# Row-sum kernel: bulk input loads moved from the SP queue to the GpSimd queue, with their buffer-reuse waits

A Trainium2 kernel in Tile, reviewed for correctness before it was run.

## The reference

~~~python
import numpy as np
def setup_inputs():
    batch, seq, dim = 32, 512, 1024
    return {
        "x": np.random.randn(batch, seq, dim).astype(np.float32),
    }
def reference(x: np.ndarray) -> np.ndarray:
    return np.sum(x, axis=-1).astype(np.float32)
import numpy as _np_drawn
_drawn = setup_inputs
def setup_inputs():
    _np_drawn.random.seed(184264718)
    return _drawn()
~~~

## The kernel before

This version passed the check below.

~~~python
from contextlib import ExitStack
import concourse.bass as bass
import concourse.tile as tile
from concourse import mybir
from concourse._compat import with_exitstack
def issue_first_load_at_entry(nc):
    main, *rest = nc.main_func.blocks
    SP = mybir.EngineType.SP
    for block in rest:
        insts = list(block.instructions)
        at = next(
            (k for k, i in enumerate(insts) if isinstance(i, mybir.InstDMACopy) and i.engine == SP),
            None,
        )
        if at is None:
            continue
        load = insts.pop(at)
        assert not load.sync_info.on_wait
        block.instructions = insts
        entry = list(main.instructions)
        k = next(k for k, i in enumerate(entry) if isinstance(i, mybir.InstDrain) and i.engine == SP)
        main.instructions = entry[:k] + [load] + entry[k:]
        return
@with_exitstack
def kernel_body(
    ctx: ExitStack,
    tc: tile.TileContext,
    x: bass.AP,
    out: bass.AP,
):
    nc = tc.nc
    nc.at_finalize(issue_first_load_at_entry)
    tc.close()
    tc.compile()
    fp32 = mybir.dt.float32
    P = 128
    batch, seq, dim = x.shape
    rows = batch * seq
    J = rows // P
    BIG = 16
    x_r = x.flatten_outer_dims()
    out_r = out.rearrange("b s -> (b s)")
    ONE = BIG
    TWO = J - ONE
    def region(first, n):
        lo, hi = first * P, (first + n) * P
        return (
            x_r[lo:hi, :].rearrange("(p j) d -> p j d", j=n),
            out_r[lo:hi].rearrange("(p j) -> p j", j=n),
        )
    x_a, out_a = region(0, ONE)
    x_b, out_b = region(ONE, TWO)
    def rows_from(j, n):
        if j < ONE:
            return x_a[:, j : j + n, :]
        return x_b[:, j - ONE : j - ONE + n, :]
    last = J // BIG - 1
    tail = last * BIG
    FIRST = 7
    c, width = 536, 488
    bufs = [
        ctx.enter_context(nc.sbuf_tensor(f"rows_{k}", [P, BIG * dim + 4], fp32))
        for k in range(3)
    ]
    sums = ctx.enter_context(nc.sbuf_tensor("sums", [P, J], fp32))
    unread = [
        ctx.enter_context(nc.psum_tensor(f"unread_{k}", [P, dim], fp32)) for k in range(4)
    ]
    def semaphore(name):
        return ctx.enter_context(nc.semaphore(name=name))
    def block_of(t, a, n):
        return t[:, a * dim : (a + n) * dim].rearrange("p (n d) -> p n d", d=dim)
    def load(dst, src, k):
        sem = semaphore(f"load_{k}")
        nc.sync.dma_start(out=dst, in_=src).then_inc(sem, 16)
        return sem
    summed = semaphore("summed")
    def vec(j, block):
        n = block.shape[1]
        return nc.vector.tensor_reduce(
            out=sums[:, j : j + n],
            in_=block,
            axis=mybir.AxisListType.X,
            op=mybir.AluOpType.add,
        )
    def halves(dst, src):
        n = src.shape[-1] // 2
        return nc.vector.tensor_tensor_reduce(
            out=src[:, :n],
            in0=src[:, :n],
            in1=src[:, n:],
            scale=1.0,
            scalar=0.0,
            op0=mybir.AluOpType.add,
            op1=mybir.AluOpType.add,
            accum_out=dst,
        )
    acts = semaphore("acts")
    n_acts = 0
    def act(j, src, landed=None):
        nonlocal n_acts
        if landed is not None:
            nc.scalar.wait_ge(landed, 16)
        if n_acts >= len(unread):
            nc.scalar.wait_ge(acts, n_acts - len(unread) + 1)
        nc.scalar.activation(
            out=unread[n_acts % len(unread)][:, :],
            in_=src,
            func=mybir.ActivationFunctionType.Copy,
            accum_out=sums[:, j : j + 1],
        ).then_inc(acts, 1)
        n_acts += 1
    t = bufs[0]
    block = block_of(t, 0, FIRST)
    landed = load(block, rows_from(tail, FIRST), "first")
    loads = [(landed, tail, block)]
    for g in range(last):
        t = bufs[(1 + g) % 3]
        if g > 0:
            nc.sync.wait_ge(summed, max(1, g - 1))
        block = block_of(t, 0, BIG)
        loads.append((load(block, rows_from(g * BIG, BIG), g), g * BIG, block))
    a = BIG - 1
    t = bufs[(1 + last) % 3]
    whole = t[:, a * dim + c : BIG * dim + 2]
    part = t[:, a * dim : a * dim + c]
    nc.vector.memset(whole[:, width + 1 :], 0.0)
    for landed, j, block in loads[:-1]:
        nc.vector.wait_ge(landed, 16)
        vec(j, block).then_inc(summed, 1)
    nc.sync.wait_ge(summed, last - 1)
    six = load(block_of(t, FIRST, 6), rows_from(tail + FIRST, 6), "six")
    two = load(block_of(t, FIRST + 6, 2), rows_from(tail + FIRST + 6, 2), "two")
    j = tail + a
    row = rows_from(j, 1)[:, 0, :]
    left = load(part, row[:, :c], "left")
    right = load(whole[:, 1 : width + 1], row[:, c:], "right")
    paired = semaphore("paired")
    pieces = (loads[-1] + (7,), (six, tail + FIRST, block_of(t, FIRST, 6), 2),
              (two, tail + FIRST + 6, block_of(t, FIRST + 6, 2), 1))
    for k, (landed, first, block, n_act) in enumerate(pieces):
        n = block.shape[1]
        nc.vector.wait_ge(landed, 16)
        for q in range(n - n_act):
            op = halves(sums[:, first + q : first + q + 1], block[:, q, :])
            if q == n - n_act - 1:
                op.then_inc(paired, 1)
        for q in range(n - n_act, n):
            act(first + q, block[:, q, :], landed if q == n - n_act else None)
    early = semaphore("early")
    nc.scalar.wait_ge(acts, 7)
    nc.scalar.wait_ge(paired, 1)
    nc.scalar.wait_ge(two, 16)
    nc.scalar.dma_start(out=out_b[:, : TWO - BIG], in_=sums[:, ONE : J - BIG]).then_inc(early, 16)
    nc.scalar.dma_start(out=out_a, in_=sums[:, :ONE]).then_inc(early, 16)
    nc.scalar.wait_ge(early, 32)
    carried = semaphore("carried")
    nc.vector.wait_ge(left, 16)
    halves(whole[:, :1], part).then_inc(carried, 1)
    nc.vector.wait_ge(right, 16)
    nc.vector.wait_ge(carried, 1)
    halves(sums[:, j : j + 1], whole).then_inc(paired, 1)
    stored = semaphore("stored")
    nc.sync.wait_ge(paired, len(pieces) + 1)
    nc.sync.wait_ge(acts, n_acts)
    nc.sync.dma_start(out=out_b[:, TWO - BIG :], in_=sums[:, J - BIG :]).then_inc(stored, 16)
    nc.sync.wait_ge(stored, 16)
_INS = ['x']
_OUTS = [((32, 512), 'float32')]
def kernel(**inputs):
    import numpy as _np
    import concourse.bacc as _bacc
    import concourse.tile as _tile
    from concourse import mybir as _mybir
    from concourse.bass_utils import run_bass_kernel_spmd as _run
    nc = _bacc.Bacc("TRN2", target_bir_lowering=False, num_devices=1)
    arrays, args = {}, []
    for name in _INS:
        a = _np.ascontiguousarray(inputs[name])
        if a.dtype.kind in "iu":
            a = a.astype(_np.int64)
        arrays[f"in_{name}_dram"] = a
        args.append(nc.dram_tensor(f"in_{name}_dram", a.shape, _mybir.dt.from_np(a.dtype), kind="ExternalInput").ap())
    for i, (shape, dtype) in enumerate(_OUTS):
        dt = _mybir.dt.from_np(_np.dtype(dtype))
        args.append(nc.dram_tensor(f"out_{i}_dram", shape, dt, kind="ExternalOutput").ap())
    with _tile.TileContext(nc) as tc:
        kernel_body(tc, *args)
    r = _run(nc, [arrays], core_ids=[0])
    got = tuple(r.results[0][f"out_{i}_dram"] for i in range(len(_OUTS)))
    return got[0]
~~~

## The change

The kernel sums 16384 rows of 1024 floats, streaming 16-row blocks through three large SBUF buffers while VectorE and ScalarE reduce them. This version keeps the first load on SP, where it is hoisted into the entry block, and issues every other load from GpSimd as a single packet. The waits that protect buffer reuse move to GpSimd with the loads. The wait before the second 16-row load is dropped because its buffer has not been used yet.

~~~diff
--- before.py
+++ after.py
@@ -71,9 +71,12 @@
     def block_of(t, a, n):
         return t[:, a * dim : (a + n) * dim].rearrange("p (n d) -> p n d", d=dim)
     def load(dst, src, k):
         sem = semaphore(f"load_{k}")
-        nc.sync.dma_start(out=dst, in_=src).then_inc(sem, 16)
+        if k == "first":
+            nc.sync.dma_start(out=dst, in_=src).then_inc(sem, 16)
+        else:
+            nc.gpsimd.dma_start(out=dst, in_=src, single_packet=True).then_inc(sem, 16)
         return sem
     summed = semaphore("summed")
     def vec(j, block):
         n = block.shape[1]
@@ -115,10 +118,10 @@
     landed = load(block, rows_from(tail, FIRST), "first")
     loads = [(landed, tail, block)]
     for g in range(last):
         t = bufs[(1 + g) % 3]
-        if g > 0:
-            nc.sync.wait_ge(summed, max(1, g - 1))
+        if g > 1:
+            nc.gpsimd.wait_ge(summed, g - 1)
         block = block_of(t, 0, BIG)
         loads.append((load(block, rows_from(g * BIG, BIG), g), g * BIG, block))
     a = BIG - 1
     t = bufs[(1 + last) % 3]
@@ -127,9 +130,9 @@
     nc.vector.memset(whole[:, width + 1 :], 0.0)
     for landed, j, block in loads[:-1]:
         nc.vector.wait_ge(landed, 16)
         vec(j, block).then_inc(summed, 1)
-    nc.sync.wait_ge(summed, last - 1)
+    nc.gpsimd.wait_ge(summed, last - 1)
     six = load(block_of(t, FIRST, 6), rows_from(tail + FIRST, 6), "six")
     two = load(block_of(t, FIRST + 6, 2), rows_from(tail + FIRST + 6, 2), "two")
     j = tail + a
     row = rows_from(j, 1)[:, 0, :]
~~~

## The check

The check is the build for the chip, then a run in the instruction-level simulator with its race detector on. The run must end, and the outputs must be finite and agree with the reference within bounds. The ways it can end:

A. it passes
B. a data race: two accesses to the same memory (SBUF, PSUM or DRAM) that nothing orders, a PSUM bank conflict among them
C. a semaphore race: a wait that different increments can meet, or an increment or clear that is not ordered with a wait and can change what the wait sees
D. deadlock or hang: instructions wait on each other for ever, whether the build finds the cycle, the simulator stops, or the run times out
E. NaN or inf turns up in an output or on the way
F. wrong values: finite, but they differ from the reference by more than the check allows
G. a read of memory that was never written or still holds another tile's data, or an access out of bounds
H. the build refuses the kernel: no space, an operand or instruction that the hardware rules do not allow, or a check of the builder such as low-precision accumulation
I. the chip stops the program with an error

## The review, before the run

**Sizes.** `J` is 128, `last` 7 and `tail` 112. Each buffer holds 16388 fp32, or 65552 bytes per partition. Three of them plus `sums` take 197168 bytes. The usable space after the descriptor scratch is about 208 KiB (Trainium skill, "SBUF — State Buffer"), so software descriptors cost no extra room.

**Buffer reuse.** "first" uses `bufs[0]`, g=0 uses `bufs[1]` and g=1 uses `bufs[2]`. All three are fresh, so none needs a wait.
- From g=2, `nc.gpsimd.wait_ge(summed, g - 1)` asks for 1, 2, 3, 4, 5.
- g=2 reuses "first", which is reduction 1. g=3 reuses g=0, reduction 2. g=6 reuses g=3, reduction 5. Every threshold is exact.
- The old `max(1, g - 1)` gave the same numbers from g=2 onward.
- The tail pieces reuse `bufs[2]`, last held by g=4, which is reduction 6. `nc.gpsimd.wait_ge(summed, last - 1)` asks for 6.
- Waits and loads moved to the same in-order stream, so each wait still precedes its load.

**The dropped wait.** Formerly the g=1 load also followed the vector `memset`, through `summed >= 1`. Now nothing orders those two. `whole` starts at column 15896, so `whole[:, width + 1 :]` is column 16385 alone. The g=1 load writes columns 0 to 16383. They share no bytes. The old version already had the first `halves` write column 15896 beside the `right` load starting at 15897, so neighbouring words were accepted.

**Progress.** GpSimd waits only on `summed`. VectorE produces it from "first" (SP) and from g=0 and g=1, which have no wait. Reduction g-1 never depends on load g, so there is no cycle. `summed` reaches 7 and the largest wait is 6.

**Other semaphores.** Each load has its own semaphore, raised by 16 once, so two loads in flight cannot satisfy each other's wait. `paired` gets 3 from the pieces and 1 from the last `halves`, and SP waits for 4. `acts` reaches 7+2+1 = 10, which is `n_acts`.

**SP without its old waits.** The final store reads `sums[:, J - BIG :]`. Columns 112 to 118 come from the first reduction. SP no longer waits on `summed`, but the last `paired` increment comes from a later VectorE instruction. The ScalarE early store already relied on that ordering for g=5.

**Entry hoist.** `issue_first_load_at_entry` takes the first SP copy. That is still "first", with no wait attached, so its assertion holds.

**Uninitialised reads.** The final 490 columns are the carried sum, 488 loaded values and the zeroed word. All are written and waited for.

**Numerics.** The arithmetic is unchanged.

**Least trust: `single_packet=True`.** The call relies on the GpSimd `dma_start` taking this option, and on each load fitting in one packet. "DMA: Bandwidth & Descriptors" gives at most 64 descriptors per packet and a preferred 4096 bytes.
- A 16-row block is one 64 KiB run per partition on both sides, because the `n` and `d` dimensions are contiguous.
- Merged, that is 8 data descriptors plus one completion per engine, well under 64. Splitting each run in two gives 17.
- Unmerged, at 4 KiB per row, it would be 8 × 16 = 128, over the limit, and a builder check could refuse it.

Contiguity makes merging likely. The 4096 bytes are a preference and not a limit. No transpose is involved, so the software path is allowed. VectorE port contention can delay descriptors but cannot change data.

Every ordering suspicion is closed by a line of code. What remains open is the builder's acceptance of the packet option.

Chances: A 0.74, B 0.05, C 0.02, D 0.03, E 0.01, F 0.02, G 0.02, H 0.09, I 0.02

Forecast: A

## The result

The version passed the check. It also gave the right result on a Trainium2 chip.

## Which parts matter

Each of these was run through the same check:

- the change without its part at lines 75 to 75 (from `nc.sync.dma_start(out=dst, in_=src).then_inc(sem, 16)`) of the kernel before: failed with a data race ("RaceCondition: Single-core race (core 0) / WRITE(rows_0) without proper synchronization with prior op WRITE(rows_0) that updates load_first to 16, but this WRITE only waited on load_first >= 0. Both are SDMA packets (numbered per (queue, engine) ring, over the whole run, in the order their producers registered them): prior is packets on HWDGE queue of SP (qSPDynamicHW) engines 0,1,2,3,4,5,6,7,8,9,10,11,12,13,14,15 (#0 on engine 0); current is packets on HWDGE queue of SP (qSPDynamicHW) engines 0,1,2,3,4,5,6,7,8,9,10,11,12,13,14,15 (#3 on engine 0): same ")
- the change without its part at lines 119 to 120 (from `if g > 0:`) of the kernel before: failed with a data race ("RaceCondition: Single-core race (core 0) / WRITE(rows_0) without proper synchronization with prior op WRITE(rows_0) that updates load_first to 16, but this WRITE only waited on load_first >= 0. Both are SDMA packets (numbered per (queue, engine) ring, over the whole run, in the order their producers registered them): prior is packets on HWDGE queue of SP (qSPDynamicHW) engines 0,1,2,3,4,5,6,7,8,9,10,11,12,13,14,15 (#0 on engine 0); current is packets on SWDGE queue 0 (qPoolDynamic) engines 0,1,2,3,4,5,6,7,8,9,10,11,12,13,14,15 (#2 on engine 0): different")
- the change without its part at lines 131 to 131 (from `nc.sync.wait_ge(summed, last - 1)`) of the kernel before: failed with a data race ("RaceCondition: Single-core race (core 0) / WRITE(rows_2) without proper synchronization with prior op WRITE(rows_2) that updates load_4 to 16, but this WRITE only waited on load_4 >= 0. Both are SDMA packets (numbered per (queue, engine) ring, over the whole run, in the order their producers registered them): prior is packets on SWDGE queue 0 (qPoolDynamic) engines 0,1,2,3,4,5,6,7,8,9,10,11,12,13,14,15 (#4 on engine 0); current is packets on SWDGE queue 0 (qPoolDynamic) engines 0,1,2,3,4,5,6,7,8,9,10,11,12,13,14,15 (#7 on engine 0): same ring (engine 0),")

## Why

The version holds because every load that overwrites a used buffer has its guarding wait earlier in the same engine's stream. Three runs with one part left out each break that pairing, and each fails with a data race.

**Loads and loop waits must move together.** `bufs[0]` is first filled by the "first" load on SP. At g=2 the buffer index is (1+2)%3 = 0, so the g=2 load writes it again. The chain that orders the two writes is:
- `load_first` reaches 16;
- VectorE waits for it and reduces the block;
- `.then_inc(summed, 1)` raises `summed` to 1;
- `nc.gpsimd.wait_ge(summed, g - 1)` at g=2 asks for 1;
- GpSimd then issues the load.

With the loads left on SP and the waits on GpSimd, nothing holds SP. The run reports a write to `rows_0` that "only waited on load_first >= 0". With the loads on GpSimd and the loop waits left on SP, the same write races from `qPoolDynamic`. Its number #2 fits g=0, g=1, g=2 counted from #0.

**The tail wait is not implied by the loop.** The last loop wait, at g=6, asks for 5, which covers "first" and g=0 to g=3. The tail pieces go into `bufs[(1 + last) % 3]`, which is `bufs[2]`, last filled at g=4. That block's reduction is the sixth, so `nc.gpsimd.wait_ge(summed, last - 1)` asks for 6. With this wait left on SP, the run reports a write to `rows_2` against `load_4`. The current packet is #7, which fits "six" after seven loop loads. The loop's coverage is exactly one short.

**Sharing a ring is not order.** The first message ends at "same" and the third says "same ring", yet both are races. In-order issue on one queue does not replace the semaphore chain.

**The dropped g=1 wait.** At g=1 the load goes to `bufs[2]`, which no earlier load has used. The only other early access is `nc.vector.memset(whole[:, width + 1 :], 0.0)`, which touches column 16385 alone. The load ends at column 16383. The pass shows that this is accepted. Had the cleared range reached back below column 16384, it would have overlapped a load with no order between them (not run).

**The final store.** SP no longer waits on `summed`. It waits for `paired` to reach 4 and `acts` to reach 10. Columns 112 to 118 come from the first reduction, which precedes the `paired` increments on VectorE. Semaphores tie it to the last increment too: `summed` at 6 gates the tail loads, and VectorE waits for `left` and `right` before the last `halves`. The whole version passed with this.

**The hoist.** `issue_first_load_at_entry` needs an SP copy without waits. Keeping "first" on SP supplies it. Moving "first" to GpSimd as well would leave the final store as the only SP copy, and the code guards that one with two `nc.sync.wait_ge` calls (not run).

**Not settled.** The build accepts `single_packet=True` on these loads. No run omits the option while the loads stay on GpSimd (the first partial run drops it together with the queue move), and no message states the descriptor count per packet, so whether the rows are merged into longer runs is unknown. The effect on speed is not shown either.

## On a chip

The version did give the right result on a Trainium2 chip, but one good run does not explore every interleaving. The pass also leaves speed open: "SBUF — State Buffer" in the Trainium skill says descriptors generated on GpSimd can be held up while VectorE holds the shared port pair, which delays loads without changing data. By that page `tensor_reduce`, which the loop uses, never contends for the pair on trn2; what the two-input `halves` calls cost is not shown.

## The review in hindsight

The forecast was right. The deciding step was "Waits and loads moved to the same in-order stream, so each wait still precedes its load", joined to the count of thresholds against reductions. The three partial runs test just that pairing, and the reported buffers, `rows_0` and `rows_2`, are the ones the review named for g=2 and for the tail.

The review also computed that the tail needs 6 while g=6 asks only for 5, which is why the tail wait cannot be left behind.

Its largest remaining doubt was `single_packet=True`, with 9 descriptors per engine if rows merge and 128 of data if they do not. The build accepted the option, but which count applies was never shown, so its descriptor counts are neither confirmed nor refuted. No real flaw stands out.

## What to carry to other kernels

When a DMA moves to another engine's queue, move every wait that guards its destination to that queue as well, including a separate wait after the loop, and check that what stays on the old queue does not lose an order it relied on; here each of the three partial moves was a data race. Recount each threshold against the last reader of the slot, because a tail load can need one more increment than the last loop trip asked for. Do not count two DMA writes of the same bytes as ordered because they share a ring: "DMA: Bandwidth & Descriptors" says the ordering an author has is the completion semaphore, and the race reports agree. Before dropping the wait on the first use of a slot, check that every other early access to that slot touches different words (fp32 here) or is ordered with the load in another way, and that nothing later relied on the wait.
